# A change to a kernel

A Trainium2 kernel in raw Bass. Each change is traced through the code before it is run; then its result is given, and at the end why.

## The inputs

From the reference program:

~~~python
D_MODEL = 1024
BATCH = 1
SEQ = 512
DEPTH = 2
GRID_W = 64
CTX_LEN = 256
N_GROUPS = 4
HEADS = 4
HEAD_DIM = D_MODEL // (N_GROUPS * HEADS)
MIX_WIDTH = N_GROUPS * HEADS * HEAD_DIM
NA_WIN_R = 8
NA_WIN_C = 16
MLA_Q_LORA = 3 * D_MODEL // 16
MLA_KV_LORA = D_MODEL // 8
MLA_NOPE = HEAD_DIM
MLA_ROPE = HEAD_DIM // 2
MLA_V = HEAD_DIM
SWA_HKV = 2
SWA_GROUP = HEADS // SWA_HKV
SWA_WINDOW = 128
DIFF_DH = HEAD_DIM // 2
D_FF = 4 * D_MODEL
BLK = 128
ROPE_BASE = 10000.0
EPS = 1e-6
NEG_INF = -1e30
IN_SIZES = (
    HEADS * HEAD_DIM, HEADS * HEAD_DIM, HEADS * HEAD_DIM,
    MLA_Q_LORA, MLA_KV_LORA, MLA_ROPE,
    HEADS * HEAD_DIM, SWA_HKV * HEAD_DIM, SWA_HKV * HEAD_DIM,
    HEADS * 2 * DIFF_DH, HEADS * 2 * DIFF_DH, HEADS * HEAD_DIM,
)
IN_COLS = sum(IN_SIZES)
kernel_name = 'hybrid_parallel_heads_dit_block'
_drawn_inputs = setup_inputs
def setup_inputs(seed: int = 0) -> dict:
    key = jax.random.key(seed)
    ks = jax.random.split(key, 21)
    f32 = jnp.float32
    def nrm(k, shape, scale):
        return jax.random.normal(k, shape, f32) * scale
    def gain(k, shape):
        return 1.0 + 0.05 * jax.random.normal(k, shape, f32)
    return {
        'x': nrm(ks[0], (BATCH, SEQ, D_MODEL), 1.0),
        'c': nrm(ks[1], (BATCH, D_MODEL), 1.0),
        'ctx': nrm(ks[2], (BATCH, CTX_LEN, D_MODEL), 1.0),
        'c_ctx': nrm(ks[3], (D_MODEL,), 1.0),
        'w_ada': nrm(ks[4], (DEPTH, D_MODEL, 6 * D_MODEL), 0.5 * D_MODEL ** -0.5),
        'b_ada': nrm(ks[5], (DEPTH, 6 * D_MODEL), 0.02),
        'norm_attn_g': gain(ks[6], (DEPTH, D_MODEL)),
        'w_in': nrm(ks[7], (DEPTH, D_MODEL, IN_COLS), D_MODEL ** -0.5),
        'na_rpb': nrm(ks[8], (DEPTH, HEADS, 2 * NA_WIN_R - 1, 2 * NA_WIN_C - 1), 0.1),
        'mla_q_norm_g': gain(ks[9], (DEPTH, MLA_Q_LORA)),
        'mla_w_uq': nrm(ks[10], (DEPTH, MLA_Q_LORA, HEADS * (MLA_NOPE + MLA_ROPE)), MLA_Q_LORA ** -0.5),
        'mla_kv_norm_g': gain(ks[11], (DEPTH, MLA_KV_LORA)),
        'mla_w_ukv': nrm(ks[12], (DEPTH, MLA_KV_LORA, HEADS * (MLA_NOPE + MLA_V)), MLA_KV_LORA ** -0.5),
        'swa_sink': nrm(ks[13], (DEPTH, HEADS), 0.5),
        'diff_lambda': nrm(ks[14], (DEPTH, 4, DIFF_DH), 0.1),
        'diff_norm_g': gain(ks[15], (DEPTH, HEAD_DIM)),
        'w_out': nrm(ks[16], (DEPTH, MIX_WIDTH, D_MODEL), MIX_WIDTH ** -0.5),
        'norm_mlp_g': gain(ks[17], (DEPTH, D_MODEL)),
        'w_up': nrm(ks[18], (DEPTH, D_MODEL, D_FF), D_MODEL ** -0.5),
        'w_down': nrm(ks[19], (DEPTH, D_FF, D_MODEL), D_FF ** -0.5),
        'final_norm_g': gain(ks[20], (D_MODEL,)),
    }
def setup_inputs(seed=0):
    import zlib
    import numpy as np
    out = dict(_drawn_inputs(seed))
    spreads = {}
    factors = {'norm_attn_g': 7.021,
     'na_rpb': 8.0,
     'mla_q_norm_g': 8.0,
     'mla_w_uq': 2.81,
     'mla_kv_norm_g': 8.0,
     'swa_sink': 8.0,
     'diff_lambda': 3.496,
     'diff_norm_g': 7.517}
    for name, (base, spread) in spreads.items():
        noise = np.random.default_rng([zlib.crc32(name.encode()), seed]).standard_normal(out[name].shape)
        drawn = base * np.exp(spread * noise) if base else spread * noise
        out[name] = jnp.asarray(drawn.astype(out[name].dtype))
    for name, factor in factors.items():
        out[name] = (out[name] * factor).astype(out[name].dtype)
    return out
~~~

## The kernel

This version passes the check below. Parts that the changes do not touch are left out, as marked.

~~~python
from contextlib import ExitStack
import numpy as np
import concourse.bass as bass
from concourse import mybir
P = 128
D = 1024
KT = D // P
S, C = 512, 256
TOK = S + C
DEPTH = 2
HEADS, DH = 4, 64
GRID_W = 64
NA_COLS = 16
QLORA, KVLORA, ROPE = 192, 128, 32
NCHUNK = 32
NQ = 4
CPQ = NCHUNK // NQ
NADA = 6 * KT
ACOLS = 512
AHC = 6 * D // ACOLS
AKB = D // (2 * P)
EPS = 1e-6
NEG = -1e30
LOWEST = -3.0e38
ROPE_BASE = 10000.0
LAM_INIT = [0.8 - 0.6 * float(np.exp(-0.3 * l)) for l in range(DEPTH)]
GROUPS = "ACBD"
TILES = {
# ... lines 29 to 34 left out
NIN = 19
MIX0 = {"A": 0, "B": 2, "C": 4, "D": 6}
SCALE = {"A": DH ** -0.5, "B": (DH + ROPE) ** -0.5, "C": DH ** -0.5, "D": (DH // 2) ** -0.5}
V_BADA, V_GATTN, V_GMLP, V_GQ, V_GKV, V_DNG, V_SINK, V_LAM = 0, 48, 56, 64, 66, 67, 68, 72
V_LEN = 72 + 128
M_ID, M_ONES, M_BONES, M_P64, M_P32, M_REP, M_RROT = range(7)
RAW, WR, ZR, PR = 3, 3, 3, 4
LAG = 3
F32 = mybir.dt.float32
F32R = mybir.dt.float32r
ALU = mybir.AluOpType
ACT = mybir.ActivationFunctionType
AXX = mybir.AxisListType.X
def segs(width):
    return [(0, S)] + ([(S, C)] if width > S else [])
class Step:
    def __init__(self, kind=None, acc=None, b=None, br=None, c=None, col=None, comps=None, done=None, first=None,
                 g=None, gin=None, h=None, hb=None, hi=None, hs=None, i=None, j=None, job=None, jobs=None, kt=None,
                 l=None, last=None, lo=None, loc=None, m=None, mix=None, mul=None, n=None, pieces=None, qlo=None,
# ... lines 54 to 56 left out
        self.kind = kind
# ... lines 58 to 63 left out
        self.done = done
# ... lines 65 to 75 left out
        self.kt = kt
        self.l = l
        self.last = last
# ... lines 79 to 96 left out
        self.tr = tr
        self.tu = tu
# ... lines 99 to 104 left out
        self.which = which
# ... lines 106 to 111 left out
class Plan:
    def __init__(self):
        self.n = {}
        self.raw = []
        self.raw_free = []
        self.big_free = []
        self.t_free = []
        self.o_free = []
        self.z_free = [[] for _ in range(ZR)]
        self.nz = 0
        self.steps = []
        self.build()
    def tick(self, name):
        self.n[name] = self.n.get(name, 0) + 1
        return self.n[name]
    def add(self, kind, **kw):
        s = Step(kind=kind, **kw)
        self.steps.append(s)
        return s
    def big(self):
        self.big_free.append(None)
        return len(self.big_free) - 1, self.tick("big_ready")
    def tbank(self):
        self.t_free.append(None)
        return len(self.t_free) - 1, self.tick("t_ready")
    def wblock(self, name, l, idx):
        b = Step(i=self.tick("split_done"))
        b.source = (name, l, idx)
        return b
    def hilo(self):
        return self.tick("hi_done"), self.tick("lo_done")
    def ada(self, l, count, where, double=False):
        for _ in range(count):
            i = self.ada_next[l]
            if i >= AHC * AKB:
                return
            self.ada_next[l] += 1
            if not double:
                self.ada_sum()
            s = self.add("ada", l=l, i=i, j=i // AKB, kt=2 * (i % AKB))
            s.where, s.par = where, (s.j % 2 if double else 1)
            s.part = self.tick("ada_part")
            s.lo_before = self.n.get("lo_done", 0)
            if double:
                self.ada_sum()
            if i % AKB == AKB - 1:
                self.ada_pending = s
    def ada_sum(self):
        s, self.ada_pending = self.ada_pending, None
        if s is None:
            return
        tu, tr = self.tbank()
        done = self.tick("ada_done")
        self.t_free[tu] = ("ada_done", done)
        for t in range(ACOLS // P):
            self.ada_at[s.l, s.j * (ACOLS // P) + t] = done
        a = self.add("adasum", l=s.l, j=s.j, tu=tu, tr=tr, done=done)
        a.where, a.par, a.part = s.where, s.par, s.part
    def ssq(self, m, width):
        a = self.tick("sq_done")
        d = self.tick("acc_done") if m else None
        self.add("ssq", m=m, width=width, sq=a, acc=d).pool = False
    def stat(self, width):
        su, br = self.big()
        std = self.tick("std_done")
        self.big_free[su] = ("std_done", std)
        self.add("stat", width=width, su=su, br=br, std=std, acc=self.n["acc_done"])
        return std
    def norm(self, l, which, width, std):
        hs = []
        for _ in range(KT):
            if which == "final":
                hs.append(self.tick("y_done"))
            else:
                t = self.tick("t_done")
                hs.append((t, *self.hilo()))
        self.h_at = hs
        self.z_free = [[] for _ in range(ZR)]
        self.add("norm", l=l, which=which, width=width, std=std, hs=hs)
    def zslot(self):
        z = self.nz % ZR
        self.nz += 1
        w, self.z_free[z] = self.z_free[z], []
        return z, w
    def inproj(self, l, g, last):
        self.nz = 0
        self.gin += {"A": 0, "C": 2, "B": 3, "D": 0}[g]
# ... lines 199 to 255 left out
        self.t_free[s.krot[0]] = ("rope_done", s.krope)
# ... lines 257 to 275 left out
        self.t_free[s.qrot[0]] = ("rope_done", s.qmul)
# ... lines 277 to 355 left out
    def mlp(self, l):
        width = TOK if l < DEPTH - 1 else S
        for qd in range(NQ):
            us = []
            for c in range(CPQ):
# ... lines 361 to 367 left out
                hi, lo = self.hilo()
                us.append(lo)
                b.end = br
                self.add("up", l=l, b=b, c=c, su=su, br=br, relu=relu, u2=u2, hi=hi, lo=lo, width=width, hs=self.h_at)
            if qd == 0:
                self.ada_sum()
            for m in range(KT):
                if l + 1 < DEPTH:
                    self.ada(l + 1, 1, "gs")
                b = self.wblock("down", l, qd * KT + m)
                su, br = self.big()
                x = self.tick("x_done")
                self.big_free[su] = ("x_done", x)
                b.end = br
                self.add("down", l=l, b=b, m=m, su=su, br=br, x=x, us=us, width=width)
                if qd == NQ - 1:
                    self.ssq(m, width)
                    self.steps[-1].after = x
        self.ada_sum()
    def build(self):
        self.nu = 0
        self.gin = 0
        self.ada_next = [0] * DEPTH
        self.ada_at = {}
        self.ada_pending = None
        self.last_out = None
        for m in range(KT):
            self.ssq(m, TOK)
            self.steps[-1].after, self.steps[-1].pool = None, True
        std = self.stat(TOK)
        self.ada(0, 4 * AKB, "pb", double=True)
        self.ada_sum()
        for l in range(DEPTH):
            self.norm(l, "attn", TOK, std)
            st = None
            for g in GROUPS:
                self.inproj(l, g, st)
                st = self.attention(l, g)
            self.outproj(l, st)
            width = TOK if l < DEPTH - 1 else S
            self.norm(l, "mlp", width, self.stat(width))
            self.mlp(l)
            std = self.stat(width)
        self.norm(DEPTH - 1, "final", S, std)
        for s in self.steps:
            s.pair, s.paired = None, False
        for n, s in enumerate(self.steps):
            if s.kind == "norm" and s.which != "final":
                a, b = [u for u in self.steps[n + 1:] if u.kind in ("in", "up")][0:2]
                a.pair, b.paired = b, True
        blocks = [s.b for s in self.steps if s.kind in ("in", "out", "up", "down")]
        users = [s for s in self.steps if s.kind in ("in", "out", "up", "down")]
        for s in self.steps:
            s.ahead = []
        for i, s in enumerate(users):
            s.ahead = [] if i == 0 else blocks[i + 2:i + 3]
        first_norm = [s for s in self.steps if s.kind == "norm"][0]
        first_norm.ahead = blocks[0:3]
        for b in blocks:
            b.before = blocks[b.i - 1 - WR].end if b.i > WR else 0
        for s in self.steps:
            if s.kind == "ada":
                s.n = len(self.raw)
                self.raw.append(("ada", s.l, s.i))
                self.raw_free.append(("ada_part", s.part))
            for b in s.ahead:
                b.n = len(self.raw)
                self.raw.append(b.source)
                self.raw_free.append(("split_done", b.i))
            s.loads = len(self.raw)
    def outproj(self, l, st):
        g = st.g
        width = TOK if l < DEPTH - 1 else S
        for hb in range(2):
            b = self.wblock("out", l, MIX0[g] + hb)
            uses = []
            for mm in range(4):
                su, br = self.big()
                x = self.tick("x_done")
                self.big_free[su] = ("x_done", x)
                uses.append(Step(m=4 * hb + mm, su=su, br=br, x=x))
            b.end = uses[-1].br
            self.add("out", l=l, g=g, b=b, hb=hb, uses=uses, width=width, mix=st.mix[1])
            if g == GROUPS[-1]:
                for u in uses:
                    self.ssq(u.m, width)
                    self.steps[-1].after = u.x
            self.last_out = uses[-1].br
def build_program(nc, xt, cvec, vecs, gfin, mats, rope, maskna, masksw, rpb, wuq, wukv,
                  w_ada, w_in, w_out, w_up, w_down, out):
    plan = Plan()
    dram = {"ada": w_ada, "in": w_in, "out": w_out, "up": w_up, "down": w_down}
    steps = plan.steps
    with ExitStack() as ctx:
        def sb(name, shape, dt=F32):
            return ctx.enter_context(nc.sbuf_tensor(name, shape, dt))
# ... lines 464 to 466 left out
        pt = sb("pt", [P, 2, 6, 2 * P], F32R)
        raw = sb("raw", [P, RAW, D])
        w_hi, w_lo = sb("w_hi", [P, WR, D], F32R), sb("w_lo", [P, WR, D], F32R)
        z = sb("z", [P, ZR, TOK])
        gs = sb("gs", [P, 2048])
        pb = sb("pb", [P, PR, TOK])
        mix_hi, mix_lo = sb("mix_hi", [P, 2, TOK], F32R), sb("mix_lo", [P, 2, TOK], F32R)
        rt = sb("rt", [P, 2, S])
        mt = sb("mt", [P, 7, P])
        mna = sb("mna", [P, GRID_W])
        zeros = sb("zeros", [P, C])
        vec = sb("vec", [P, DEPTH, V_LEN])
        gf = sb("gf", [P, KT])
        cv, cs = sb("cv", [P, KT, 2]), sb("cs", [P, KT, 2])
        ada = sb("ada", [P, DEPTH, NADA, 2])
        amul = sb("amul", [P, KT, 2])
        otmp = sb("otmp", [DH, 2, 2 * P])
        col = sb("col", [P, 8, 8])
        eps = sb("eps", [P, 1])
        lam = sb("lam", [P, 8])
        nsink = sb("nsink", [P, HEADS])
        dgain = sb("dgain", [P, 1])
        MX, MX2, NM, L, ES, R, RL = range(7)
        big = [ctx.enter_context(nc.psum_tensor(f"big{i}", [P, 1024], F32)) for i in range(2)]
        tb = [ctx.enter_context(nc.psum_tensor(f"tb{i}", [P, 512], F32)) for i in range(2)]
        ob = [ctx.enter_context(nc.psum_tensor(f"ob{i}", [P, 512], F32)) for i in range(2)]
        def semaphore(name):
            return ctx.enter_context(nc.semaphore(name))
        acc_done = semaphore("acc_done")
        ada_done = semaphore("ada_done")
        ada_part = semaphore("ada_part")
        bias_done = semaphore("bias_done")
        big_ready = semaphore("big_ready")
        cexp_done = semaphore("cexp_done")
        cn_done = semaphore("cn_done")
        const_in = semaphore("const_in")
        diff_done = semaphore("diff_done")
        dve_step = semaphore("dve_step")
        exp_done = semaphore("exp_done")
        group_in = semaphore("group_in")
        half_done = semaphore("half_done")
        hi_done = semaphore("hi_done")
        hi_split = semaphore("hi_split")
        lam_dot = semaphore("lam_dot")
        lam_exp = semaphore("lam_exp")
        ln_done = semaphore("ln_done")
        lo_done = semaphore("lo_done")
        mix_done = semaphore("mix_done")
        mix_half = semaphore("mix_half")
        nmax_done = semaphore("nmax_done")
        o_ready = semaphore("o_ready")
        osum_done = semaphore("osum_done")
        pnorm_done = semaphore("pnorm_done")
        r_done = semaphore("r_done")
        relu_done = semaphore("relu_done")
        rope_done = semaphore("rope_done")
        silu_done = semaphore("silu_done")
        split_done = semaphore("split_done")
        sq_done = semaphore("sq_done")
        std_done = semaphore("std_done")
        t_done = semaphore("t_done")
        t_ready = semaphore("t_ready")
        u2_done = semaphore("u2_done")
        x_done = semaphore("x_done")
        x_in = semaphore("x_in")
        y_done = semaphore("y_done")
        z_done = semaphore("z_done")
        zeros_done = semaphore("zeros_done")
        raw_in = [semaphore(f"raw_in{i}") for i in range(RAW)]
        bias_in = [semaphore(f"bias_in{i}") for i in range(2)]
        out_done = [semaphore(f"out_done{i}") for i in range(PR)]
        sems = {"split_done": split_done, "t_ready": t_ready, "lo_done": lo_done, "z_done": z_done, "exp_done": exp_done,
                "bias_done": bias_done, "x_done": x_done, "relu_done": relu_done, "std_done": std_done,
                "rope_done": rope_done, "ada_done": ada_done, "ada_part": ada_part,
                "mix_done": mix_done}
        block = ctx.enter_context(nc.Block())
        def big_free(use):
            name, value = plan.big_free[use - 2]
            return sems[name], value
        def t_free(use):
            name, value = plan.t_free[use - 2]
            return sems[name], value
        def qk(slot, part):
            return arena[:, 2 * slot + part, :]
        vals = arena[:, 12:16, :].rearrange("p a b -> p (a b)").rearrange(
            "p (t h s d) -> p t h s d", t=6, h=HEADS, s=2)
        def ada_acc(s, v):
            k = 2 * s.par + v
            return pb[:, k, 0:ACOLS] if s.where == "pb" else gs[:, k * ACOLS:(k + 1) * ACOLS]
        def as32(ap):
            return ap.bitcast(F32)
        attns = [s for s in steps if s.kind == "attn"]
        group_no = {}
        for k, s in enumerate(attns):
            group_no[s.l, s.g] = k
        @block.sync
        def _(sp):
            for dst, src in ((vec[:, :, :], vecs), (gf[:, :], gfin), (cv[:, :, :], cvec),
                             (mt[:, :, :], mats), (mna[:, :], maskna)):
                sp.dma_start(dst, src).then_inc(const_in, 16)
            at = 0
            def blocks_until(n):
                nonlocal at
                while at < n:
                    name, l, idx = plan.raw[at]
                    if at >= RAW:
                        freed_by, value = plan.raw_free[at - RAW]
                        sp.wait_ge(sems[freed_by], value)
                    sp.dma_start(raw[:, at % RAW, :], dram[name][l, idx]).then_inc(raw_in[at % RAW], 16)
                    at += 1
            blocks_until(2)
            sp.dma_start(x[:, :, :], xt).then_inc(x_in, 16)
            for s in steps:
                blocks_until(s.loads)
                if s.kind == "in":
                    if s.first:
# ... lines 583 to 585 left out
                        if s.g == "A":
                            if s.l:
                                sp.wait_ge(ada_done, plan.ada_at[s.l, NADA - 1])
                            for h in range(2):
                                sp.dma_start(gs[:, h * 1024:(h + 1) * 1024], rpb[s.l, h]).then_inc(bias_in[h], 16)
# ... lines 591 to 597 left out
                if s.kind == "attn" and s.g == "A":
                    for h in range(2, HEADS):
                        sp.wait_ge(bias_done, max(u.bias[1] for u in s.units if u.h == h - 2 and u.biased))
                        sp.dma_start(gs[:, (h - 2) * 1024:(h - 1) * 1024], rpb[s.l, h]).then_inc(bias_in[h - 2], 16)
                if s.kind == "norm" and s.which == "final":
# ... lines 603 to 608 left out
        def _(pool):
            def split_lo(b):
                pool.wait_ge(hi_split, b.i)
                sl = (b.i - 1) % WR
                pool.tensor_tensor(w_lo[:, sl, :], raw[:, b.n % RAW, :], as32(w_hi[:, sl, :]), ALU.subtract).then_inc(split_done, 1)
            for s in steps:
                if s.kind == "ssq" and s.pool:
# ... lines 616 to 622 left out
                if s.kind == "attn" and s.g != "D":
# ... lines 624 to 626 left out
                    for t in range(2):
                        pool.wait_ge(osum_done, max(j.sum for j in s.jobs if j.h // 2 == t))
                        zz = z[:, t, 0:width]
                        pool.tensor_copy(mix_hi[:, t, 0:width], zz).then_inc(mix_half, 1)
# ... lines 631 to 633 left out
        def _(act):
            def hi_copy(dst, src, value):
                act.activation(dst, src, ACT.Copy).then_inc(hi_done, 1)
            def rope_hi(s_hi, s_sum, src, slot, width):
                act.wait_ge(rope_done, s_sum)
                hi_copy(qk(slot, 0)[:, 0:width], src, s_hi)
            def rsqrt(dst, tmp, total, n, value):
                act.activation(tmp, total, ACT.Ln, bias=eps[:, :], scale=1.0 / n).then_inc(ln_done, 1)
                act.wait_ge(ln_done, value)
                act.activation(dst, tmp, ACT.Exp, scale=-0.5).then_inc(std_done, 1)
            def split_hi(b):
                act.wait_ge(raw_in[b.n % RAW], 16 * (b.n // RAW + 1))
                if b.before:
                    act.wait_ge(big_ready, b.before)
                act.activation(w_hi[:, (b.i - 1) % WR, :], raw[:, b.n % RAW, :], ACT.Copy).then_inc(hi_split, 1)
            act.wait_ge(const_in, 16 * 5)
            act.activation(amul[:, :, :], cv[:, :, :], ACT.Exp, scale=-1.0).then_inc(cexp_done, 1)
            act.wait_ge(x_in, 16)
            act.wait_ge(zeros_done, 2)
            for s in steps:
# ... lines 654 to 684 left out
                elif s.kind == "vpost":
                    for p in s.pieces:
                        act.wait_ge(t_ready, p.tr)
                        src = tb[p.tu % 2][:, 0:p.n * P].rearrange("p (t h d) -> p t h d", t=p.n, h=2)
                        hi_copy(vals[:, p.kt:p.kt + p.n, 2 * s.slot:2 * s.slot + 2, 0, :], src, p.hi)
                elif s.kind == "rope":
                    rope_hi(s.hi, s.sum, z[:, s.z, 0:s.width], s.slot, s.width)
                elif s.kind == "bprep":
                    act.wait_ge(ada_done, s.ada_before)
                    act.wait_ge(z_done, s.zd)
                    act.activation(pb[:, 0, 0:s.wq], z[:, 0, 0:s.wq], ACT.Square).then_inc(sq_done, 1)
# ... lines 696 to 712 left out
                    for t, (u, hl) in enumerate(s.v):
                        act.wait_ge(t_ready, u[1])
                        hi_copy(vals[:, 2 * t:2 * t + 2, :, 0, :],
                                tb[u[0] % 2][:, :].rearrange("p (t h d) -> p t h d", t=2, h=HEADS), hl[0])
                elif s.kind == "attn":
                    sc = SCALE[s.g]
                    act.wait_ge(ada_done, s.ada_before)
                    if s.g == "D":
                        act.wait_ge(lam_dot, 2 * s.l + 2)
                        act.activation(lam[:, 2:4], lam[:, 0:2], ACT.Exp).then_inc(lam_exp, 1)
                    for i in range(len(s.units) + LAG + 1):
                        j = i - LAG - 1
                        if 0 <= j < len(s.units) and s.units[j].job.tiles[-1][0] == s.units[j].qt and s.units[j].last:
                            job = s.units[j].job
                            act.wait_ge(o_ready, job.ready)
                            if job.ou >= 2:
                                act.wait_ge(osum_done, plan.o_free[job.ou - 2])
                            act.activation(otmp[:, job.ou % 2, :], ob[job.ou % 2][DH:P, 0:2 * P], ACT.Copy).then_inc(half_done, 1)
                        j = i - LAG
                        if 0 <= j < len(s.units) and s.units[j].last:
# ... lines 733 to 737 left out
                            for p in u.pieces[:1]:
                                act.wait_ge(t_ready, p.tr)
                                hi_copy(pt[:, 0, p.kt:p.kt + p.n, qc:qc + P],
                                        tb[p.tu % 2][:, 0:p.n * P].rearrange("p (t q) -> p t q", t=p.n), p.hi)
                        if i < len(s.units):
# ... lines 743 to 746 left out
                            if i >= PR:
                                v = s.units[i - PR]
                                act.wait_ge(t_ready, (v if v.last else s.units[i - PR + 1]).pieces[-1].tr)
                            src = pr if u.biased else big[u.su % 2][:, S - u.wl:S + C]
                            ins = act.activation(pr, src, ACT.Exp, bias=c[:, NM:NM + 1], scale=sc, accum_out=c[:, L:L + 1])
# ... lines 752 to 756 left out
                        if 0 <= j < len(s.units) and s.units[j].last:
                            u = s.units[j]
                            qc = (u.qt % 2) * P
                            for p in u.pieces[1:]:
                                act.wait_ge(t_ready, p.tr)
                                hi_copy(pt[:, 0, p.kt:p.kt + p.n, qc:qc + P],
                                        tb[p.tu % 2][:, 0:p.n * P].rearrange("p (t q) -> p t q", t=p.n), p.hi)
                    if s.g == "D":
# ... lines 765 to 772 left out
                        for t, d in enumerate(s.dn):
                            act.wait_ge(cn_done, d.done)
                            act.activation(mix_hi[:, t, 0:width], z[:, t, 0:width], ACT.Copy).then_inc(mix_half, 1)
                elif s.kind == "up":
# ... lines 777 to 783 left out
        def _(dve):
            steps_done = [0]
            def link(ins):
                steps_done[0] += 1
                ins.then_inc(dve_step, 1)
                dve.wait_ge(dve_step, steps_done[0])
            def lo_sub(dst, src, hi, value, hi_value):
                dve.wait_ge(hi_done, hi_value)
                dve.tensor_tensor(dst, src, as32(hi), ALU.subtract).then_inc(lo_done, 1)
            def low(s, k):
                shift = 0 if s.which == "attn" else 3 * KT
                dve.wait_ge(hi_done, s.hs[k][1])
                for v, (c0, n) in enumerate(segs(s.width)):
                    ins = dve.scalar_tensor_tensor(out=h_lo[:, k, c0:c0 + n], in0=pb[:, k % PR, c0:c0 + n],
                                                   scalar=ada[:, s.l, shift + k, v:v + 1],
                                                   in1=as32(h_hi[:, k, c0:c0 + n]), op0=ALU.add, op1=ALU.subtract)
                ins.then_inc(lo_done, 1)
# ... lines 801 to 807 left out
            link(dve.reciprocal(amul[:, :, :], amul[:, :, :]))
            dve.tensor_tensor(cs[:, :, :], cv[:, :, :], amul[:, :, :], ALU.mult).then_inc(silu_done, 1)
            dve.wait_ge(silu_done, 1)
            n_bias = [0, 0]
            for s in steps:
                if s.kind == "ssq" and not s.pool:
                    dve.wait_ge(sq_done, s.sq)
                    if s.m:
                        if s.m > 1:
                            dve.wait_ge(acc_done, s.acc - 1)
                        dve.tensor_tensor(z[:, 2, 0:s.width], z[:, 2, 0:s.width], z[:, s.m % 2, 0:s.width], ALU.add).then_inc(acc_done, 1)
                elif s.kind == "ada":
                    dve.wait_ge(raw_in[s.n % RAW], 16 * (s.n // RAW + 1))
                    if s.kt:
                        dve.wait_ge(ada_part, s.part - 1)
                    elif s.lo_before:
                        dve.wait_ge(lo_done, s.lo_before)
                    for k in range(2):
                        for v in range(2):
                            acc, w, scalar = ada_acc(s, v), raw[:, s.n % RAW, k * ACOLS:(k + 1) * ACOLS], cs[:, s.kt + k, v:v + 1]
                            if s.kt + k == 0:
                                ins = dve.tensor_scalar(acc, w, scalar, None, ALU.mult)
                            else:
                                ins = dve.scalar_tensor_tensor(out=acc, in0=w, scalar=scalar, in1=acc, op0=ALU.mult, op1=ALU.add)
                        if k == 0:
                            link(ins)
                    ins.then_inc(ada_part, 1)
                elif s.kind == "adasum":
                    j0, n = s.j * (ACOLS // P), ACOLS // P
                    dve.wait_ge(t_ready, s.tr)
                    dve.tensor_tensor(ada[:, s.l, j0:j0 + n, :], tb[s.tu % 2][:, 0:2 * n].rearrange("p (m v) -> p m v", v=2),
                                      vec[:, s.l, V_BADA + j0:V_BADA + j0 + n].unsqueeze(2).broadcast_to([P, n, 2]),
                                      ALU.add).then_inc(ada_done, 1)
                elif s.kind == "norm":
                    dve.wait_ge(std_done, s.std)
                    if s.which != "final":
                        base = 0 if s.which == "attn" else 3 * KT
                        gcol = V_GATTN if s.which == "attn" else V_GMLP
                        dve.wait_ge(ada_done, plan.ada_at[s.l, base + 2 * KT - 1])
                        link(dve.scalar_tensor_tensor(out=amul[:, :, :], in0=ada[:, s.l, base + KT:base + 2 * KT, :], scalar=1.0,
                                                      in1=vec[:, s.l, gcol:gcol + KT].unsqueeze(2).broadcast_to([P, KT, 2]),
                                                      op0=ALU.add, op1=ALU.mult))
                    for k in range(KT):
                        if s.which == "final":
                            if k >= PR:
                                dve.wait_ge(out_done[k % PR], 16)
                            dve.scalar_tensor_tensor(out=pb[:, k % PR, 0:S], in0=x[:, k, 0:S], scalar=gf[:, k:k + 1],
                                                          in1=z[:, 1, 0:S], op0=ALU.mult, op1=ALU.mult).then_inc(y_done, 1)
                            continue
                        t, hi, lo = s.hs[k]
                        if k >= PR:
                            dve.wait_ge(lo_done, s.hs[k - PR][2])
                        for v, (c0, n) in enumerate(segs(s.width)):
                            ins = dve.scalar_tensor_tensor(out=pb[:, k % PR, c0:c0 + n], in0=x[:, k, c0:c0 + n],
                                                           scalar=amul[:, k, v:v + 1], in1=z[:, 1, c0:c0 + n],
                                                           op0=ALU.mult, op1=ALU.mult)
                        ins.then_inc(t_done, 1)
                        if k:
                            low(s, k - 1)
                    if s.which != "final":
                        low(s, KT - 1)
                elif s.kind == "in":
                    if s.what in ("q", "k"):
                        dve.wait_ge(big_ready, s.br)
                        lo_sub(qk(s.slot, 1)[:, 0:s.width], big[s.su % 2][:, 0:s.width], qk(s.slot, 0)[:, 0:s.width], s.lo, s.hi)
                elif s.kind == "vpost":
                    for p in s.pieces:
                        dve.wait_ge(t_ready, p.tr)
                        src = tb[p.tu % 2][:, 0:p.n * P].rearrange("p (t h d) -> p t h d", t=p.n, h=2)
                        v = vals[:, p.kt:p.kt + p.n, 2 * s.slot:2 * s.slot + 2]
                        lo_sub(v[:, :, :, 1, :], src, v[:, :, :, 0, :], p.lo, p.hi)
                elif s.kind == "rope":
# ... lines 880 to 884 left out
                    dve.tensor_tensor(dve_tmp[0], zt[:, 0:S], rt[:, 0, :], ALU.mult)
                    dve.wait_ge(t_ready, s.tr)
                    ins = dve.tensor_tensor(dve_tmp[1], tb[s.tu % 2][:, 0:S], rt[:, 1, :], ALU.mult)
                    ins.then_inc(rope_done, 1)
# ... lines 889 to 892 left out
                elif s.kind == "bprep":
# ... lines 894 to 903 left out
                    dve.wait_ge(big_ready, s.rep[1])
                    dve.wait_ge(t_ready, s.krot[1])
                    rep = big[s.rep[0] % 2]
                    dve.tensor_tensor(pb[:, 1, 0:S], rep[:, 0:S], rt[:, 0, :], ALU.mult)
# ... lines 908 to 918 left out
                    dve.wait_ge(z_done, s.qz)
                    dve.wait_ge(t_ready, s.qrot[1])
                    dve.tensor_tensor(pb[:, 0, 0:S], pb[:, 3, 0:S], rt[:, 0, :], ALU.mult)
                    dve.tensor_tensor(pb[:, 2, 0:S], tb[s.qrot[0] % 2][:, 0:S], rt[:, 1, :], ALU.mult).then_inc(rope_done, 1)
                    dve.wait_ge(rope_done, s.qmul)
                    dve.tensor_tensor(pb[:, 3, 0:S], pb[:, 0, 0:S], pb[:, 2, 0:S], ALU.add).then_inc(rope_done, 1)
                    dve.wait_ge(rope_done, s.qrope)
                    lo_sub(qk(2, 1)[:, 0:s.wq], pb[:, 3, 0:s.wq], qk(2, 0)[:, 0:s.wq], s.qhl[1], s.qhl[0])
                    for t, (u, hl) in enumerate(s.v):
                        dve.wait_ge(t_ready, u[1])
                        v = vals[:, 2 * t:2 * t + 2]
                        lo_sub(v[:, :, :, 1, :], tb[u[0] % 2][:, :].rearrange("p (t h d) -> p t h d", t=2, h=HEADS),
                               v[:, :, :, 0, :], hl[1], hl[0])
                elif s.kind == "attn":
# ... lines 933 to 944 left out
                    for i in range(len(s.units) + LAG + 1):
                        if i < len(s.units):
                            u = s.units[i]
                            c = col[:, u.un % 8, :]
                            if u.biased:
# ... lines 950 to 964 left out
                                if i >= PR:
                                    dve.wait_ge(t_ready, s.units[i - PR].pieces[-1].tr)
                                dve.wait_ge(big_ready, u.br)
                                pr = pb[:, u.un % PR, :]
# ... lines 969 to 972 left out
                                dve.tensor_tensor_reduce(pr[:, u.wl:u.w], sl[:, S:S + C], zeros[:, :], 1.0, c[:, MX2:MX2 + 1],
                                                              ALU.add, ALU.max, c[:, MX:MX + 1]).then_inc(bias_done, 1)
                                dve.wait_ge(bias_done, u.bias[1])
                            else:
# ... lines 977 to 993 left out
                        if 0 <= j < len(s.units) and s.units[j].last:
                            u = s.units[j]
                            qc = (u.qt % 2) * P
                            for p in u.pieces[:1]:
                                dve.wait_ge(t_ready, p.tr)
                                lo_sub(pt[:, 1, p.kt:p.kt + p.n, qc:qc + P],
                                       tb[p.tu % 2][:, 0:p.n * P].rearrange("p (t q) -> p t q", t=p.n),
# ... lines 1001 to 1019 left out
                        if 0 <= j < len(s.units) and s.units[j].last:
                            u = s.units[j]
                            qc = (u.qt % 2) * P
                            for p in u.pieces[1:]:
                                dve.wait_ge(t_ready, p.tr)
                                lo_sub(pt[:, 1, p.kt:p.kt + p.n, qc:qc + P],
                                       tb[p.tu % 2][:, 0:p.n * P].rearrange("p (t q) -> p t q", t=p.n),
# ... lines 1027 to 1038 left out
                elif s.kind in ("out", "down"):
                    uses = s.uses if s.kind == "out" else [s]
                    gate = 2 * KT if s.kind == "out" else 5 * KT
                    dve.wait_ge(ada_done, plan.ada_at[s.l, gate + KT - 1])
                    for u in uses:
                        dve.wait_ge(big_ready, u.br)
# ... lines 1045 to 1060 left out
        def _(pe):
            def mm(dst, lhs, rhs, start, stop):
                return pe.matmul(dst, lhs, rhs, start=start, stop=stop)
            def dense_pair(s, act_hi, act_lo):
# ... lines 1065 to 1077 left out
            def dense(dst, wsl, act_hi, act_lo, ks, wcols, width, need=None):
                n = len(ks)
                for i, k in enumerate(ks):
                    if need is not None:
                        pe.wait_ge(lo_done, need[i])
                    wc = wcols(k)
                    for p, (w, a) in enumerate(((w_hi, act_hi), (w_hi, act_lo), (w_lo, act_hi))):
                        for c0, m in segs(width):
                            ins = mm(dst[:, c0:c0 + m], w[:, wsl, wc:wc + P], a(k)[:, c0:c0 + m],
                                     i == 0 and p == 0, i == n - 1 and p == 2)
                return ins
            def plain(dst, terms, width):
                for c0, m in segs(width):
                    for i, (w, a) in enumerate(terms):
                        ins = mm(dst[:, c0:c0 + m], w, a[:, c0:c0 + m], i == 0, i == len(terms) - 1)
                return ins
            def mat(i):
                return mt[:, i, :]
            def b_prep(s):
# ... lines 1097 to 1111 left out
                if s.krot[0] >= 2:
                    pe.wait_ge(*t_free(s.krot[0]))
                plain(tb[s.krot[0] % 2], [(mat(M_RROT)[r], z[r, 1, :])], S).then_inc(t_ready, 1)
                pe.wait_ge(cn_done, s.cn[0])
                for t, u in enumerate([s.q[0][0], s.q[1][0], s.qr]):
# ... lines 1117 to 1126 left out
                if s.qrot[0] >= 2:
                    pe.wait_ge(*t_free(s.qrot[0]))
                plain(tb[s.qrot[0] % 2], [(mat(M_P32), pb[:, 3, :])], S).then_inc(t_ready, 1)
                for t, (u, _) in enumerate(s.v):
                    if u[0] >= 2:
                        pe.wait_ge(*t_free(u[0]))
                    for j in range(2):
                        c = (2 * t + j) * P
                        ins = mm(tb[u[0] % 2][:, j * 256:(j + 1) * 256], z[:, 2, c:c + P], ukv[:, 256:512], True, True)
                    ins.then_inc(t_ready, 1)
            def operands(g, h, t):
                if g == "A":
                    return [(h // 2, 2 + h // 2, slice(DH * (h % 2), DH * (h % 2) + DH))]
                if g == "C":
                    return [(h % 2, 2, slice(DH * (h // 2), DH * (h // 2) + DH))]
                if g == "B":
                    return [(h // 2, 3 + h // 2, slice(DH * (h % 2), DH * (h % 2) + DH)),
                            (2, 5, slice(ROPE * h, ROPE * h + ROPE))]
                c = 2 * h + t
                return [(c // 4, 2 + c // 4, slice(32 * (c % 4), 32 * (c % 4) + 32))]
            def transposes(u, pieces):
                if u.df:
                    pe.wait_ge(diff_done, u.df)
                else:
                    pe.wait_ge(pnorm_done, u.pn)
                for p in pieces:
                    if p.tu >= 2:
                        pe.wait_ge(*t_free(p.tu))
                    for n in range(p.n):
                        c = p.col + n * P
                        ins = pe.transpose(tb[p.tu % 2][:, n * P:(n + 1) * P], pb[:, u.un % PR, c:c + P], mat(M_ID))
                    ins.then_inc(t_ready, 1)
            def values(s, u):
                job = u.job
                pe.wait_ge(lo_done, u.pieces[-1].lo)
                if job.ou >= 2:
                    pe.wait_ge(osum_done, plan.o_free[job.ou - 2])
                hv = job.h // 2 if s.g == "C" else job.h
                kts = [4, 5] + sorted({k for _, loc in job.tiles for k in loc})
                for n, kt in enumerate(kts):
                    cols = [qt % 2 for qt, loc in job.tiles if kt >= 4 or kt in loc]
                    c = slice(cols[0] * P, (cols[-1] + 1) * P)
                    for part in range(2):
                        ins = mm(ob[job.ou % 2][:, c], vals[:, kt, hv, :, :].rearrange("p s d -> p (s d)"),
                                 pt[:, part, kt, c], n == 0 and part == 0, n == len(kts) - 1 and part == 1)
                ins.then_inc(o_ready, 1)
            def attn(s):
                pe.wait_ge(lo_done, s.qlo)
                for i in range(len(s.units) + LAG + 1):
                    if i < len(s.units):
# ... lines 1177 to 1181 left out
                        for a, b, k0 in parts:
                            ops = [(qk(qs, qp)[r, q], qk(ks, kp)[r, k0:k0 + b - a])
                                   for qs, ks, r in operands(s.g, u.h, u.t) for qp, kp in ((0, 0), (1, 0), (0, 1))]
                            for n, (w, m) in enumerate(ops):
                                ins = mm(big[u.su % 2][:, a:b], w, m, n == 0, n == len(ops) - 1)
                        ins.then_inc(big_ready, 1)
                    j = i - LAG
                    transposed = s.units[j] if 0 <= j < len(s.units) and s.units[j].last else None
                    if transposed:
                        transposes(transposed, transposed.pieces[:1])
                    j = i - LAG - 1
                    if 0 <= j < len(s.units) and s.units[j].job.tiles[-1][0] == s.units[j].qt and s.units[j].last:
                        values(s, s.units[j])
                    if transposed:
                        transposes(transposed, transposed.pieces[1:])
                if s.g == "D":
                    for t, d in enumerate(s.dn):
                        width = TOK if s.l < DEPTH - 1 else S
                        pe.wait_ge(sq_done, d.sq)
                        if d.su >= 2:
                            pe.wait_ge(*big_free(d.su))
                        plain(big[d.su % 2], [(mat(M_BONES), pb[:, t, :])], width).then_inc(big_ready, 1)
            pe.wait_ge(const_in, 16 * 5)
            for s in steps:
                if s.kind == "adasum":
                    pe.wait_ge(ada_part, s.part)
                    if s.tu >= 2:
                        pe.wait_ge(*t_free(s.tu))
                    for m in range(ACOLS // P):
                        for v in range(2):
                            ins = mm(tb[s.tu % 2][:, 2 * m + v:2 * m + v + 1], ada_acc(s, v)[:, m * P:(m + 1) * P],
                                     mat(M_ONES)[:, 0:1], True, True)
                    ins.then_inc(t_ready, 1)
                elif s.paired:
                    continue
                elif s.pair is not None:
                    dense_pair(s, h_hi, h_lo)
                elif s.kind == "stat":
                    pe.wait_ge(acc_done, s.acc)
                    if s.su >= 2:
                        pe.wait_ge(*big_free(s.su))
                    plain(big[s.su % 2], [(mat(M_ONES), z[:, 2, :])], s.width).then_inc(big_ready, 1)
                elif s.kind == "in":
                    pe.wait_ge(split_done, s.b.i)
                    if s.su >= 2:
                        pe.wait_ge(*big_free(s.su))
                    ins = dense(big[s.su % 2], (s.b.i - 1) % WR, lambda k: h_hi[:, k, :], lambda k: h_lo[:, k, :], range(KT),
                                lambda k: k * P, s.width, [hh[2] for hh in s.hs])
                    ins.then_inc(big_ready, 1)
                elif s.kind == "vpost":
                    pe.wait_ge(z_done, s.zd)
                    for p in s.pieces:
                        if p.tu >= 2:
                            pe.wait_ge(*t_free(p.tu))
                        for j in range(p.n):
                            kt = p.kt + j
                            ins = pe.transpose(tb[p.tu % 2][:, j * P:(j + 1) * P], z[:, s.z, kt * P:(kt + 1) * P], mat(M_ID))
                        ins.then_inc(t_ready, 1)
                elif s.kind == "rope":
                    pe.wait_ge(z_done, s.zd)
                    if s.tu >= 2:
                        pe.wait_ge(*t_free(s.tu))
                    plain(tb[s.tu % 2], [(mat(M_P64 if s.g == "C" else M_P32), z[:, s.z, :])], S).then_inc(t_ready, 1)
                elif s.kind == "bprep":
                    b_prep(s)
# ... lines 1247 to 1271 left out
def _matrices():
# ... lines 1273 to 1276 left out
    def rot(n):
        r = np.zeros((n, n), np.float32)
        for d in range(n // 2):
            r[d + n // 2, d] = -1.0
            r[d, d + n // 2] = 1.0
        return r
    m[:, M_P64] = np.kron(np.eye(2), rot(64))
    m[:, M_P32] = np.kron(np.eye(4), rot(32))
    m[DH:DH + ROPE, M_REP] = np.tile(np.eye(ROPE), (1, HEADS))
    m[DH:DH + ROPE, M_RROT] = np.tile(rot(ROPE), (1, HEADS))
    return m
def _rope_table(dim):
    nf = dim // 4
    freqs = (np.float32(ROPE_BASE) ** (-np.arange(nf, dtype=np.float32) / np.float32(nf))).astype(np.float32)
    t = np.arange(S)
    row, column = (t // GRID_W).astype(np.float32), (t % GRID_W).astype(np.float32)
    ang = np.concatenate([row[:, None] * freqs, column[:, None] * freqs], axis=1).astype(np.float32)
    f = np.arange(P) % (dim // 2)
    return np.stack([np.cos(ang)[:, f].T, np.sin(ang)[:, f].T], axis=1).astype(np.float32)
def _column_mask():
    qc = np.arange(P) % GRID_W
    c0 = np.clip(qc - NA_COLS // 2, 0, GRID_W - NA_COLS)[:, None]
    kc = np.arange(GRID_W)[None, :]
    return np.where((kc >= c0) & (kc < c0 + NA_COLS), 0.0, NEG).astype(np.float32)
def _window_mask():
    q, k = np.arange(P)[:, None], np.arange(P)[None, :]
    return np.concatenate([np.where(k >= q, 0.0, NEG), np.zeros((P, P)), np.where(k <= q, 0.0, NEG)], axis=1).astype(np.float32)
def _cols(v):
    return v.reshape(-1, P).T
# ... lines 1306 to 1318 left out
def _w_in_blocks(w):
    a, b, c, d = 0, 768, 1120, 1632
    order = list(range(a, a + 768))
    order += list(range(b, b + QLORA)) + list(range(b + 320, b + 352)) + [-1] * 32 + list(range(b + QLORA, b + 320))
    for h in (0, 2, 1, 3):
        order += list(range(c + DH * h, c + DH * (h + 1)))
    order += list(range(c + 256, c + 512)) + list(range(d, d + 768))
    padded = np.concatenate([w, np.zeros_like(w[:, :, :1])], axis=2)
    return np.ascontiguousarray(
        padded[:, :, order].reshape(DEPTH, KT, P, NIN, P).transpose(0, 3, 2, 1, 4)).reshape(DEPTH, NIN, P, D)
def _blocks(w, n):
    return np.ascontiguousarray(w.reshape(DEPTH, KT, P, n, P).transpose(0, 3, 2, 1, 4)).reshape(DEPTH, n, P, D)
def _rpb_windows(rpb):
    qc, kc = np.arange(GRID_W)[:, None], np.arange(GRID_W)[None, :]
    dc = np.clip(kc - qc + NA_COLS - 1, 0, 2 * NA_COLS - 2)
    win = rpb[:, :, :, dc].transpose(0, 1, 3, 2, 4)
    pad = np.zeros_like(win[:, :, :, :1])
    both = np.stack([np.concatenate([win, pad], axis=3), np.concatenate([pad, win], axis=3)], axis=2)
    return np.ascontiguousarray(both).reshape(DEPTH, HEADS, P, 1024)
def kernel(x, c, ctx, c_ctx, w_ada, b_ada, norm_attn_g, w_in, na_rpb, mla_q_norm_g, mla_w_uq, mla_kv_norm_g, mla_w_ukv,
# ... lines 1339 to 1374 left out
    args = {k: nc.dram_tensor(k + "_dram", v.shape, F32, kind="ExternalInput").ap() for k, v in arrays.items()}
    out = nc.dram_tensor("out_dram", (P, KT, S), F32, kind="ExternalOutput").ap()
# ... lines 1377 to 1381 left out
~~~

## The check

Each version is built for the chip and then run in the instruction-level simulator with its race detector on. The run must end, and the outputs must be finite and agree with the reference within bounds. A version can fail by a data race, a semaphore race, a deadlock, NaN or inf, wrong values, a read of memory that it has not written, or a refusal by the build. The simulator fills memory that was never written with NaN and refuses most reads of bytes that still belong to an earlier tile. The race detector takes semaphore waits and drains, with what follows from them, as order. Queue order serves between TensorE's matmuls and transposes, except in the row-tile case below; on another engine it does not order a compute instruction's write after an earlier compute instruction's read, whatever the distance. It also counts as data races, when nothing orders them, two engines on one PSUM bank and 32-partition quadrant, reads included; two matmuls from different row tiles of one tiling mode into one bank and quadrant; and two Pool instructions in which different Q7 cores both read or both write the same 16 partitions, the cores being counted from each operand's start partition. A wait on an engine's compute instruction covers its earlier compute instructions. Most reads of SBUF or PSUM bytes last written under another tensor's name are refused, padding included.

## Change 1, to the kernel above

~~~diff
--- before.py
+++ after.py
@@ -149,7 +149,7 @@
             if not double:
                 self.ada_sum()
             s = self.add("ada", l=l, i=i, j=i // AKB, kt=2 * (i % AKB))
-            s.where, s.par = where, (s.j % 2 if double else 1)
+            s.where, s.par = where, (s.j // 2 % 2 if double else 1)
             s.part = self.tick("ada_part")
             s.lo_before = self.n.get("lo_done", 0)
             if double:
@@ -395,7 +395,19 @@
             self.ssq(m, TOK)
             self.steps[-1].after, self.steps[-1].pool = None, True
         std = self.stat(TOK)
-        self.ada(0, 4 * AKB, "pb", double=True)
+        for pair in range(2):
+            for kb in range(AKB):
+                self.ada(0, 1, "pb", double=True)
+                if kb == 0:
+                    tu, tr = self.tbank()
+                s = self.add("adamm", l=0, j=2 * pair + 1, i=(2 * pair + 1) * AKB + kb, kt=2 * kb, tu=tu, tr=tr)
+                s.last = kb == AKB - 1
+                s.freed = ("t_ready", tr) if s.last else ("ada_mm", self.tick("ada_mm"))
+            s.done = self.tick("ada_done")
+            self.t_free[tu] = ("ada_done", s.done)
+            for t in range(ACOLS // P):
+                self.ada_at[0, s.j * (ACOLS // P) + t] = s.done
+            self.ada_next[0] += AKB
         self.ada_sum()
         for l in range(DEPTH):
             self.norm(l, "attn", TOK, std)
@@ -430,6 +442,10 @@
                 s.n = len(self.raw)
                 self.raw.append(("ada", s.l, s.i))
                 self.raw_free.append(("ada_part", s.part))
+            if s.kind == "adamm":
+                s.n = len(self.raw)
+                self.raw.append(("ada", s.l, s.i))
+                self.raw_free.append(s.freed)
             for b in s.ahead:
                 b.n = len(self.raw)
                 self.raw.append(b.source)
@@ -495,6 +511,7 @@
         acc_done = semaphore("acc_done")
         ada_done = semaphore("ada_done")
         ada_part = semaphore("ada_part")
+        ada_mm = semaphore("ada_mm")
         bias_done = semaphore("bias_done")
         big_ready = semaphore("big_ready")
         cexp_done = semaphore("cexp_done")
@@ -538,6 +555,7 @@
         sems = {"split_done": split_done, "t_ready": t_ready, "lo_done": lo_done, "z_done": z_done, "exp_done": exp_done,
                 "bias_done": bias_done, "x_done": x_done, "relu_done": relu_done, "std_done": std_done,
                 "rope_done": rope_done, "ada_done": ada_done, "ada_part": ada_part,
+                "ada_mm": ada_mm,
                 "mix_done": mix_done}
         block = ctx.enter_context(nc.Block())
         def big_free(use):
@@ -832,7 +850,7 @@
                         if k == 0:
                             link(ins)
                     ins.then_inc(ada_part, 1)
-                elif s.kind == "adasum":
+                elif s.kind == "adasum" or s.kind == "adamm" and s.last:
                     j0, n = s.j * (ACOLS // P), ACOLS // P
                     dve.wait_ge(t_ready, s.tr)
                     dve.tensor_tensor(ada[:, s.l, j0:j0 + n, :], tb[s.tu % 2][:, 0:2 * n].rearrange("p (m v) -> p m v", v=2),
@@ -1203,7 +1221,22 @@
                         plain(big[d.su % 2], [(mat(M_BONES), pb[:, t, :])], width).then_inc(big_ready, 1)
             pe.wait_ge(const_in, 16 * 5)
             for s in steps:
-                if s.kind == "adasum":
+                if s.kind == "adamm":
+                    pe.wait_ge(raw_in[s.n % RAW], 16 * (s.n // RAW + 1))
+                    if s.kt == 0:
+                        pe.wait_ge(silu_done, 1)
+                        if s.tu >= 2:
+                            pe.wait_ge(*t_free(s.tu))
+                    for k in range(2):
+                        for m in range(ACOLS // P):
+                            c = k * ACOLS + m * P
+                            ins = mm(tb[s.tu % 2][:, 2 * m:2 * m + 2], raw[:, s.n % RAW, c:c + P], cs[:, s.kt + k, :],
+                                     c == s.kt == 0, s.kt + k == KT - 1 and m == ACOLS // P - 1)
+                    if s.last:
+                        ins.then_inc(t_ready, 1)
+                    else:
+                        ins.then_inc(ada_mm, 1)
+                elif s.kind == "adasum":
                     pe.wait_ge(ada_part, s.part)
                     if s.tu >= 2:
                         pe.wait_ge(*t_free(s.tu))
~~~

### Trace

1. The hunks, in diff order.
 - `ada`: `s.par` becomes `s.j // 2 % 2` when `double`. It picks the `pb` slots of the accumulators.
 - `build`: 16 vector steps become two passes of four `ada` and four `adamm` steps. New plan ticks on `t_ready`, `ada_mm` and `ada_done`. `t_free`, `ada_at` and `ada_next` are filled by hand.
 - `build`, raw list: each `adamm` takes a `raw` slot, with `s.freed` as its release.
 - `ada_mm`: one new semaphore, also put in `sems`.
 - Vector queue: the `adasum` branch also serves the last `adamm` of a column block.
 - TensorE queue: an `adamm` branch with matmuls from `raw` and `cs` into `tb`.

2. Plan indices. `AKB` is 4.
 - Pass 0: `ada` gives i = 0..3 (j = 0). `adamm` gives i = 4..7 (j = 1). `ada_next[0]` goes from 4 to 8.
 - Pass 1: `ada` gives i = 8..11 (j = 2). `adamm` gives i = 12..15 (j = 3). `ada_next[0]` ends at 16, the count that the old call also left.
 - `par` is 0 for j = 0 and 1 for j = 2, so `pb` slots 0,1 and 2,3 are each used once here. No block is skipped or repeated.

3. Banks and `t_ready`. The calls to `tbank` run in this order:
 - `adamm` j=1: tu=0, tr=1.
 - The pending `ada_sum` for j=0, emitted inside the first `ada` call of pass 1: tu=1, tr=2.
 - `adamm` j=3: tu=2, tr=3.
 - The trailing `ada_sum` for j=2: tu=3, tr=4.

 TensorE meets the incrementing steps in the same order, so its increments 1, 2, 3, 4 match. tu=2 waits on `t_free[0] = ("ada_done", 1)`, and tu=3 waits on `t_free[1]`, which is `ada_done` 2. Both name the vector read of the bank being reused, so there is no bank conflict.

4. Does a single `start` corrupt the four column pairs in the bank? `c == s.kt == 0` is true only for k=0, m=0 in the first step. That matmul clears the written bits of the whole bank. Columns 2:4, 4:6 and 6:8 then find clear bits and overwrite; later trips add. The Trainium skill's page on PSUM names exactly this idiom, with disjoint columns, and says `last_mm` has no effect. `adasum` j=0 writes `tb[1]`, and it falls between the two `adamm` groups. This closes.

5. Operands. The stationary operand is `raw[:, slot, c:c+P]`, [128,128] F32. The moving one is `cs[:, s.kt + k, :]`, [128,2] F32. The output is [128,2] F32 in PSUM. Column 2m+v sums `raw[p, c+..] * cs[p, kt+k, v]` over p and over the eight k rows, the value that the accumulate-then-ones path formed. The layout suits the `rearrange("p (m v) -> p m v", v=2)` read. `cs` is guarded by `pe.wait_ge(silu_done, 1)` at kt=0.

6. Raw ring. `ada` takes even n and `adamm` odd n, from 0 to 15.
 - n=3 goes to slot 0 after `ada_part` 1 (n=0). n=4 goes to slot 1 after `ada_mm` 1 (n=1).
 - n=7 is the last `adamm` of pass 0, freed by `t_ready` 1, so n=10 waits for that.
 - n=15 is freed by `t_ready` 3, which waits for TensorE's last read.
 - `ada_mm` ticks 1..3 then 4..6, matching the six non-last increments.

 Each `raw_in` wait, `16 * (s.n // RAW + 1)`, sees only its slot's successive DMAs. Ring reuse is ordered.

7. Can the ring now lock? TensorE executes `stat` before the first `adamm`, and that needs `acc_done`. The input chain starts with `sp.dma_start(x[:, :, :], xt)`, issued after only `blocks_until(2)`, so `x` does not wait for the ring. The vector queue at the last `adamm` of pass 0 waits for `t_ready` 1. That needs n=7, which needs n=4 read by vector step i=2, an earlier step. No cycle shows.

8. Vector accumulators. i=8 has kt=0 and `lo_before` 0, so it starts without a wait, into `pb` slots 2,3, which nothing in this phase used. Later trips wait on `ada_part`, and `link` covers k=0 to k=1. The first norm overwrites `pb` after the vector queue has waited for `t_ready` 4, behind TensorE's reads. This closes.

9. Completion counts on `ada_done`. The ticks are: `adamm` j=1 at 1, `adasum` j=0 at 2, `adamm` j=3 at 3 (`s.done` set after the four trips of pass 1), `adasum` j=2 at 4. The vector queue increments in that order, so values agree. The map becomes:
 - `ada_at[0, 0..3]` = 2
 - `ada_at[0, 4..7]` = 1
 - `ada_at[0, 8..11]` = 4
 - `ada_at[0, 12..15]` = 3

 The map is no longer increasing in the column index. Does any reader take the highest column as the latest?

10. The first norm does: `dve.wait_ge(ada_done, plan.ada_at[s.l, base + 2 * KT - 1])`. With base 0 and `KT` 8 this is `ada_at[0, 15]`, so the wait is for 3. The next instruction reads `in0=ada[:, s.l, base + KT:base + 2 * KT, :]`, columns 8..15. Columns 8..11 come from `adasum` j=2, whose completion is 4. In the old plan j=3 finished last and column 15 carried 4.

11. Does anything else order that pair? On the vector queue the j=2 `tensor_tensor` into `ada` is immediately followed by the norm's `dve.wait_ge(std_done, s.std)`. `std_done` comes from the scalar engine's chain over `stat`, which does not depend on the j=2 result. `t_ready` 4 precedes the write. The wait for 3 covers the j=3 write and everything earlier, but not the write after it. The enclosing `link` waits only after the read. The Trainium skill's vector engine page says the pipeline drain does not make a same-engine read after write safe, and that a semaphore, one intervening vector op or strict ordering removes the stale read. No instruction stands between these two, only waits. The read of `ada[:, 0, 8:12, :]` is unordered with its write.

12. Remaining readers. `low` uses columns 0..7, completions 1 and 2, both within the wait for 3. The left-out lines of the scalar engine and of the attention code cannot insert anything between the two vector steps, since the `adasum` and `norm` branches of the vector queue are printed whole.

13. Weighing. Arithmetic, banks, ring and progress hold. The one fault is the norm's wait at 3 where its data needs 4. It sits in the program on every schedule, at the first norm, ahead of any output comparison. The forecast is a data race on `ada` between two vector instructions.

Verdict before the run: it fails with a data race (chance of passing: 4 in 100).

### Result

The version failed with a data race.

~~~text
RaceCondition: Single-core race (core 0)
READ(ada) without proper synchronization with prior op WRITE(ada) which is DVE instruction #42, but this READ is only synchronized with DVE instructions through #41.
Prior Instruction I-4099 : DVE TensorTensor wait:S[t_ready]>=4 out=[dt.float32@ada_set+16:[[192, 128], [1, 8]]] in=[dt.float32@tb1_set:[[512, 128], [1, 8]], dt.float32@vec_set+8:[[400, 128], [1, 4], [0, 2]]] op=AluOpType.add  update:S[ada_done]++1
Current Instruction I-4102 : DVE TensorScalarPtr wait:S[ada_done]>=3 out=[dt.float32@amul_set:[[16, 128], [1, 16]]] in=[dt.float32@ada_set+16:[[192, 128], [1, 16]], 1, dt.float32@vec_set+48:[[400, 128], [1, 8], [0, 2]]] op0=AluOpType.add reverse0=False op1=AluOpType.mult reverse1=False apply_transpose=False is_tensor_scalar_addr=False is_scalar_tensor_tensor=True is_tensor_tensor_scan=False negate_second_output=False  update:S[dve_step]++1
~~~

## Trying a fix

Steps 9 to 11 found this fault. I-4099, DVE instruction #42, is the j=2 write of `ada` columns 8..11, completion 4; I-4102 is the norm's read, waiting for `ada_done` 3. A repair can wait for the largest completion over the columns the norm uses.

~~~diff
--- before.py
+++ after.py
@@ -862,5 +862,5 @@
                         base = 0 if s.which == "attn" else 3 * KT
                         gcol = V_GATTN if s.which == "attn" else V_GMLP
-                        dve.wait_ge(ada_done, plan.ada_at[s.l, base + 2 * KT - 1])
+                        dve.wait_ge(ada_done, max(plan.ada_at[s.l, base + t] for t in range(2 * KT)))
                         link(dve.scalar_tensor_tensor(out=amul[:, :, :], in0=ada[:, s.l, base + KT:base + 2 * KT, :], scalar=1.0,
                                                       in1=vec[:, s.l, gcol:gcol + KT].unsqueeze(2).broadcast_to([P, KT, 2]),
~~~

At the first norm the maximum over columns 0..15 is 4, so the wait covers the j=2 write and every earlier one, including what `low` reads. That increment is earlier on the same queue, so no deadlock arises. Later column blocks finish in rising order, so the other printed waits on a highest column still hold. The remaining risk is a fault past the first norm, in a left-out reader or the outputs; banks, ring and counts recount cleanly. Chance of passing: 91 in 100.

The patched version passed the check.

The run confirms that the printed wait was the fault and that, in the simulator, the norm, the later layers and the outputs hold with it mended; the patched version was not run on a chip. The patch cures the fault. It gives up no part of the change and adds only the order that the read needs. No other printed wait needs mending, since the later column blocks finish in rising order.

## Why change 1 failed

A wait for at least a count covers only the increments up to that count, so a single wait on behalf of several columns must reach at least the largest completion among them. The message bears this out on a single queue, and the Trainium skill's vector engine page agrees that the drain does not make a same-engine read after write safe. With no vector instruction between the pair, a chip could read stale values; no chip run shows it. Before the change, blocks finished in ascending j, so the last column carried the latest count.

The trace in hindsight. The forecast was right, and steps 9 to 11 decided it. Step 8 is loose in saying that i=8 "starts without a wait": the `ada` branch always waits on `raw_in` first, and the waits on `ada_part` and `lo_done` are the ones skipped. The verdict does not rest on that. The pass of the patched version, whose only difference is the norm's wait, settles for the simulator the doubts on the shared bank, the raw ring, operand legality and progress in steps 4 to 7. Step 12 mentions left-out lines but rests on the two printed vector branches.

To carry over. When a change reorders the producers that share one counting semaphore, recheck each wait that takes the count of the highest index as the latest: unless something else gives the order, it must reach at least the largest count over everything read on the strength of it, even on the same vector queue.
